# A change to a kernel

A Trainium2 kernel in Tile. Each change is traced through the code before it is run; then its result is given, and at the end why.

## The inputs

From the reference program:

~~~python
D_MODEL = 1024
BATCH = 1
SEQ = 512
DEPTH = 1
GRID_W = 64
CTX_LEN = 256
N_ADA = 6
DIFF_HEADS = 8
DIFF_DH = 64
Q_W = 2 * DIFF_HEADS * DIFF_DH
K_W = 2 * DIFF_HEADS * DIFF_DH
V_W = DIFF_HEADS * 2 * DIFF_DH
ATTN_OUT = V_W
Q_BLK = 128
ROPE_BASE = 10000.0
SGU_CHUNK = 128
SGU_GROUPS = 8
SGU_W = 1024
SGU_GROUP_W = SGU_W // SGU_GROUPS
Z_W = 2 * SGU_W
GATE_W = 2 * D_MODEL
IN_W = Q_W + K_W + V_W + Z_W + GATE_W
PEER_HEADS = 8
PEER_N_KEYS = 128
PEER_N_EXPERTS = PEER_N_KEYS * PEER_N_KEYS
PEER_TOPK = 16
PEER_PK_DIM = 128
PEER_Q_DIM = 2 * PEER_PK_DIM
PEER_BLK = 128
RMS_EPS = 1e-6
DEPTH_2 = 2
N_MIXERS = 2
RWKV_HEAD = 64
RWKV_HEADS = D_MODEL // RWKV_HEAD
DECAY_LORA = 64
AAA_LORA = 64
MV_LORA = 32
GATE_LORA = 160
GN_EPS = 64e-5
N_RWKV_BRANCHES = 6
ATT_HEADS = 16
QK_HEAD = 64
V_HEAD = 64
Q_LORA = 256
KV_LORA = 128
IDX_HEADS = 8
IDX_DIM = 64
TOPK_MAX = 256
Q_BLOCK = 128
DSA_IN = Q_LORA + KV_LORA + IDX_DIM + IDX_HEADS
REL_BUCKETS = 32
REL_MAX_DIST = 128
def setup_inputs(seed=0):
    out = dict(first_inputs(seed))
    for name, value in second_inputs(seed + 1).items():
        if name != "x":
            out[name + "_2"] = value
    return out
def setup_inputs(seed=0):
    import zlib
    import numpy as np
    out = dict(_drawn_inputs(seed))
    spreads = {}
    factors = {'g_pre_mix': 4.968,
     'g_post_mix': 6.045,
     'g_post_ffn': 8.0,
     'b_gate': 8.0,
     'lambda_q1': 4.087,
     'lambda_q2': 8.0,
     'lambda_k2': 3.921,
     'subln_g': 7.364,
     'sgu_ln_g': 7.849,
     'sgu_ln_b': 7.892,
     'sgu_b': 7.763,
     'rwkv_w1_2': 5.348,
     'rwkv_w2_2': 5.242,
     'rwkv_a0_2': 5.475,
     'rwkv_k_k_2': 8.0,
     'rwkv_k_a_2': 5.014,
     'rwkv_lnx_g_2': 8.0,
     'rwkv_lnx_b_2': 8.0,
     'dsa_q_norm_g_2': 8.0,
     'dsa_kv_norm_g_2': 8.0,
     'dsa_kidx_g_2': 8.0,
     'dsa_kidx_b_2': 8.0,
     'ffn_conv_b_2': 5.959}
    for name, (base, spread) in spreads.items():
        noise = np.random.default_rng([zlib.crc32(name.encode()), seed]).standard_normal(out[name].shape)
        drawn = base * np.exp(spread * noise) if base else spread * noise
        out[name] = __import__('jax').numpy.asarray(drawn.astype(out[name].dtype))
    for name, factor in factors.items():
        out[name] = (out[name] * factor).astype(out[name].dtype)
    return out
~~~

## The kernel

This version passes the check below. Parts that the changes do not touch are left out, as marked.

~~~python
import math
from contextlib import ExitStack
import numpy as np
import concourse.bass as bass
import concourse.tile as tile
from concourse import mybir
F32 = mybir.dt.float32
F32R = mybir.dt.float32r
BF16 = mybir.dt.bfloat16
U32 = mybir.dt.uint32
AF = mybir.ActivationFunctionType
OP = mybir.AluOpType
# ... lines 13 to 214 left out
class Builder:
# ... lines 216 to 226 left out
    def split(self, src, hi, lo, he="act", le="dve"):
# ... lines 228 to 234 left out
        (nc.vector if le == "dve" else nc.gpsimd).tensor_tensor(lo, src, hi.bitcast(F32), op=OP.subtract)
# ... lines 236 to 392 left out
    def phase_in(self, cx):
# ... lines 394 to 400 left out
        with ExitStack() as c:
            sp = c.enter_context(self.pool(name="in_s", bufs=1))
            wp = c.enter_context(self.pool(name="in_w", bufs=3))
# ... lines 404 to 463 left out
        def context():
            for k in range(KT):
# ... lines 466 to 473 left out
                yield
        return context()
    def ada_rest(self, ctx):
# ... lines 477 to 489 left out
        yield
        for i in range(32):
# ... lines 492 to 494 left out
            yield
# ... lines 496 to 500 left out
        yield
# ... lines 502 to 513 left out
    def phase_proj(self, ctx):
# ... lines 515 to 521 left out
        with ExitStack() as c:
            tp = c.enter_context(self.pool(name="sg_t", bufs=2))
            pp = c.enter_context(self.pool(name="sg_p", bufs=2, space=PSUM))
            with ExitStack() as cz:
# ... lines 526 to 534 left out
                bg, cx = self.context
                for half in range(2):
                    slabs = [ws.get(), ws.get()]
                    for t in range(4):
# ... lines 539 to 541 left out
                        next(bg, None)
# ... lines 543 to 578 left out
            bg = self.ada_rest(c)
            for i in range(8):
                slab = ws.get()
                for m in range(2):
# ... lines 583 to 585 left out
                    next(bg, None)
                    if j % 2:
                        next(bg, None)
# ... lines 589 to 595 left out
            for i in range(4):
                slab = ws.get()
                for m in range(2):
# ... lines 599 to 601 left out
                    next(bg, None)
                    next(bg, None)
# ... lines 604 to 606 left out
            for _ in bg:
                pass
# ... lines 609 to 883 left out
    def to_t(self, tiles, scale, bias, hi, lo, tp):
        nc = self.nc
        for k in range(KT):
# ... lines 887 to 889 left out
            if scale is None:
                self.split(px, hi[:, k], lo[:, k])
            else:
                h = tp.tile([128, 512], F32, name="mga", tag="mga")
                nc.vector.tensor_scalar(h, px, scale[:, k:k + 1], bias[:, k:k + 1], op0=OP.mult, op1=OP.add)
                self.split(h, hi[:, k], lo[:, k], "act", "pool" if k % 2 else "dve")
    def phase_peer(self):
# ... lines 897 to 901 left out
        with ExitStack() as c:
# ... lines 903 to 962 left out
            def between():
                nonlocal spent, n
                n += 1
                while spent < total * (n - 24) / (8 * len(EARLY) - 24):
                    d = next(work, None)
# ... lines 968 to 978 left out
            for _ in work:
                pass
# ... lines 981 to 1088 left out
    def route(self, ctx, val, idx, ss, iota, pp):
# ... lines 1090 to 1098 left out
        def choose(t):
# ... lines 1100 to 1106 left out
            yield 0.6
            for h in range(8):
# ... lines 1109 to 1117 left out
                yield 2.0
# ... lines 1119 to 1127 left out
            yield 1.0
# ... lines 1129 to 1132 left out
            yield 0.6
# ... lines 1134 to 1136 left out
            for a in range(2):
                for h in range(0, 8, 2):
# ... lines 1139 to 1145 left out
                    yield 1.2
            for p in pend:
                reduce(*p)
            yield 1.2
# ... lines 1150 to 1155 left out
            yield 0.5
# ... lines 1157 to 1161 left out
                blocks[q // 8] = gp.tile([128, 128, 32], F32, name="gs", tag="gs")
            gs = blocks[q // 8]
            pg = pp.tile([128, 4, 128], F32, name="psc", tag="psc")
            for r in range(4):
                nc.tensor.matmul(pg[:, r], ob[:, r], oa[:, r], start=True, stop=True)
            nc.scalar.copy(gs[:, :, q % 8 * 4:q % 8 * 4 + 4].rearrange("p i t -> p t i"), pg)
            if q % 8 == 7:
                nc.sync.dma_start(out=self.d_g[q // 8], in_=blocks.pop(q // 8))
        def spread(q):
            tt = tts[q // 32]
            k = q % 32 * 4
            oa = op_.tile([128, 4, 128], F32, name="oa", tag="oa")
            ob = op_.tile([128, 4, 128], F32, name="ob", tag="ob")
            V.tensor_tensor(oa, iota.unsqueeze(1).to_broadcast([128, 4, 128]), tt[:, 0, k:k + 4].unsqueeze(2).to_broadcast([128, 4, 128]), op=OP.is_equal)
            for r in range(4):
                V.tensor_scalar(ob[:, r], iota, tt[:, 1, k + r:k + r + 1], tt[:, 2, k + r:k + r + 1], op0=OP.is_equal, op1=OP.mult)
            queue.append((q, oa, ob))
            if len(queue) > 2:
                place()
        def steps():
            yield from choose(0)
            for t in range(4):
                nxt = choose(t + 1) if t < 3 else iter(())
                debt = 0.0
                for q in range(32 * t, 32 * t + 32):
                    spread(q)
                    yield 1.65
                    debt += choice / 30
                    while debt > 0:
                        d = next(nxt, None)
                        if d is None:
                            break
                        debt -= d
                        yield d
                yield from nxt
            while queue:
                place()
                yield 0.9
        choice = 0.6 + 16.0 + 1.6 + 8 * 1.2 + 1.2 + 0.5
        return steps(), 4 * choice + 128 * 1.65 + 1.8
    def phase_rwkv(self, d_src, d_dst):
        nc, A = self.nc, self.A
        dt = self.dram.tile
        self.d_r = dt([8, 128, 512], F32, name="d_r")
        self.d_p = dt([8, 128, 520], F32, name="d_p")
        self.d_pi = dt([8, 128, 512], F32, name="d_pi")
        self.d_a = dt([8, 128, 512], F32, name="d_a")
        self.d_gt = dt([4, 128, 1024], F32, name="d_gt")
        self.d_rv = dt([4, 128, 1024], F32, name="d_rv")
        self.d_l1 = dt([8, 128, 8, 128], F32, name="d_l1")
        self.d_l2 = dt([8, 128, 8, 128], F32, name="d_l2")
        self.d_bk = dt([8, 128, 8, 128], F32, name="d_bk")
        self.d_rt = dt([8, 128, 8, 64], F32, name="d_rt")
        self.d_u = dt([16, 8, 64, 64], F32, name="d_u")
        self.d_y = dt([16, 8, 64, 64], F32, name="d_y")
        with ExitStack() as c:
            rp = c.enter_context(self.pool("rw_c"))
            rwc = rp.tile([128, A["rwc"].shape[1]], F32, name="rwc")
            nc.sync.dma_start(out=rwc, in_=A["rwc"])
            pc = rp.tile([128, 8, 8], F32, name="pc")
            bon = rp.tile([128, 4, 16], F32, name="bon")
            with ExitStack() as c2:
                self.acc_pool(c2)
                self.rwkv_prep(c2, rwc, pc, bon)
            self.right.close()
            with ExitStack() as c2:
                self.acc_pool(c2, 2)
                self.rwkv_chain(c2, rwc, pc, bon, d_src, d_dst)
    def rwkv_prep(self, c, rwc, pc, bon):
        nc, A, ws = self.nc, self.A, self.ws
        V, G, S_ = nc.vector, nc.gpsimd, nc.scalar
        mask = rwc[:, 0:128].rearrange("p (a t) -> p a t", a=2)
        bo = rwc[:, 384:512]
        acc = lambda: self.acc.tile([128, 512], F32, name="acc", tag="acc")
        sp = c.enter_context(self.pool("rg_s"))
        oka = sp.tile([128, 8], F32, name="oka")
        mixall = self.cols[:, COLS["mix0"][0]:COLS["mix5"][1]].rearrange("p (a k) -> p a k", a=6)
        V.tensor_scalar(oka, self.colv("k_a"), -1.0, 1.0, op0=OP.mult, op1=OP.add)
        xp = c.enter_context(self.pool("rg_x", 8))
        for t in range(2, 4):
# ... lines 1242 to 1249 stand in the diff
                    h = xp.tile([128, 512], F32R, name="xmh", tag="xmh")
                    l = xp.tile([128, 512], F32R, name="xml", tag="xml")
                    f = tmp(k)
                    fs.append(f)
                    V.scalar_tensor_tensor(f, xx[:, k], mixall[:, i, k:k + 1], xT[:, k], op0=OP.mult, op1=OP.add)
                    S_.copy(h, f)
                    out.append((h, l))
# ... lines 1257 to 1262 stand in the diff
            l = slab[1].rearrange("p (k c) -> p k c", k=KT)
            cs = slice(m * 128, m * 128 + 128)
            for k in range(KT):
                self.mm3(ps, (h[:, k, cs], l[:, k, cs]), x[k], first and k == 0, last and k == KT - 1)
        with ExitStack() as c2:
            lp = c2.enter_context(self.pool("rl_s"))
            lt = c2.enter_context(self.pool("rl_t", 2))
            e0 = lp.tile([128, 520], F32, name="e0")
# ... lines 1271 to 1277 stand in the diff
            gl = lp.tile([128, 2, 512], F32R, name="gl")
            slab = ws.get()
            ps = acc()
            gt(slab, 0, mixed(3, in_w), ps, True, False)
            gt(slab, 1, mixed(4, in_w), ps, False, True)
            x = mixed(5, in_w)
            u = lt.tile([128, 512], F32, name="lu", tag="lu")
            S_.activation(u[0:64], ps[0:64], AF.Tanh)
            S_.copy(u[64:128], ps[64:128])
            self.split(u, uh, ul)
            slab = ws.get()
# ... lines 1289 to 1304 stand in the diff
                    o = lt.tile([128, 512], F32, name="lo", tag="P" if j % 2 else "lo")
                    S_.activation(o, ps, AF.Sigmoid, bias=self.colv("a0")[:, j - 8:j - 7])
                    S_.dma_start(out=self.d_a[j - 8], in_=o)
            slab = ws.get()
            for t in range(4):
                for half in range(2):
                    o = lt.tile([128, 512], F32, name="go", tag="P" if half else "lo")
                    ps = acc()
                    for m in range(2):
                        cs = slice(m * 1024 + half * 512, m * 1024 + half * 512 + 512)
                        ts_ = slice(t * 128, t * 128 + 128)
                        self.mm3(ps, (gh[:, m, ts_], gl[:, m, ts_]), (slab[0][:, cs], slab[1][:, cs]), m == 0, m == 1)
                    S_.copy(o, ps)
                    S_.dma_start(out=self.d_gt[t, :, half * 512:half * 512 + 512], in_=o)
            def products(j):
                wp = lt.tile([128, 8, 65], F32, name="wp", tag="lu")
                G.memset(wp[:, :, 0:1], 0.0)
                S_.activation(wp[:, :, 1:65], wsig[:, j].rearrange("p (c t) -> p c t", c=8), AF.Exp, scale=-math.exp(-0.5))
                P = lt.tile([128, 8, 65], F32, name="P", tag="P")
                V.tensor_tensor_scan(P.rearrange("p c t -> p (c t)"), wp.rearrange("p c t -> p (c t)"), e0, 0.0, op0=OP.mult, op1=OP.add)
                nc.sync.dma_start(out=self.d_p[j], in_=P.rearrange("p c t -> p (c t)"))
                G.tensor_scalar(pc[:, j], P[:, :, 64], 1.0, 0.0, op0=OP.mult, op1=OP.add)
                Pi = wsig[:, j]
                V.reciprocal(Pi.rearrange("p (c t) -> p c t", c=8), P[:, :, 1:65])
                nc.sync.dma_start(out=self.d_pi[j], in_=Pi)
            ws.lo_eng = "pool"
            for q in range(4):
                slab = ws.get()
                for m in range(2):
                    products(2 * q + m)
# ... lines 1335 to 1341 stand in the diff
        halves = ((0, slice(0, 64)), (1, slice(64, 128)))
        c8 = lambda a: a.rearrange("p (c t) -> p c t", c=8)
        with ExitStack() as c2:
            lp = c2.enter_context(self.pool("rp_l", 2))
            bp = c2.enter_context(self.pool("rp_b"))
            pp = c2.enter_context(self.pool("rp_p", 2, space=PSUM))
            ar = bp.tile([128, 2, 2, 8, 64], F32, name="ar")
            G.memset(ar, 0.0)
            st = {}
            def front(j):
                r = lp.tile([128, 512], F32, name="rj", tag="rj")
                a = bp.tile([128, 512], F32, name="aj", tag="aj")
                P = lp.tile([128, 8, 65], F32, name="P", tag="P")
                Pi = lp.tile([128, 8, 64], F32, name="Pi", tag="Pi")
                nc.sync.dma_start(out=P.rearrange("p c t -> p (c t)"), in_=self.d_p[j])
                nc.sync.dma_start(out=r, in_=self.d_r[j])
                nc.sync.dma_start(out=Pi.rearrange("p c t -> p (c t)"), in_=self.d_pi[j])
                nc.sync.dma_start(out=a, in_=self.d_a[j])
                st[j] = [r, a, P, Pi]
            f2 = lambda a: a.rearrange("p a t -> p (a t)")
            def scores(j):
                bk = st[j][4]
                la = bp.tile([128, 8, 2, 64], F32, name="la", tag="la")
                l2 = bp.tile([128, 8, 2, 64], F32, name="l2", tag="l2")
                st[j] += [la, l2]
                for q in range(4):
                    ps = pp.tile([128, 512], F32, name="rps", tag="rps")
                    for i in range(2):
                        for hp in range(2):
                            nc.tensor.matmul(ps[:, i * 256 + hp * 128:i * 256 + hp * 128 + 128], f2(bk[:, 2 * q + i, hp:hp + 2]),
                                             ar[:, hp, :, 2 * q + i], start=True, stop=True)
                    pv = ps.rearrange("p (x a t) -> p x a t", x=4, a=2)
                    for a_, dst in ((0, la), (1, l2)):
                        V.tensor_tensor(dst[:, 2 * q:2 * q + 2].rearrange("p c h t -> p (c h) t"), pv[:, :, a_],
                                        mask[:, a_].unsqueeze(1).to_broadcast([128, 4, 64]), op=OP.mult)
            def spill(j):
                r, a, P, Pi, bk, la, l2 = st.pop(j)
                bkn = bp.tile([128, 8, 2, 64], F32, name="bkn", tag="bkn")
                for hp, rs in halves:
                    pt = pp.tile([128, 8, 64], F32, name="rpt", tag="rpt")
                    for i in range(8):
                        nc.tensor.transpose(pt[:, i], f2(bk[rs, i, hp:hp + 2]), self.ident[rs, rs])
                    S_.copy(bkn[:, :, hp], pt)
                    if hp == 0:
                        yield
                pb = acc()
                for t in range(4):
                    nc.tensor.matmul(pb[:, 2 * t:2 * t + 2], r[:, t * 128:t * 128 + 128], bo[:, 0:128:64], start=True, stop=True)
                S_.copy(bon[:, :, 2 * j:2 * j + 2], pb[:, 0:8].rearrange("p (t h) -> p t h", h=2))
                for hp, rs in halves:
                    nc.sync.dma_start(out=self.d_u[2 * j + hp].rearrange("c s t -> s c t"), in_=la[rs, :, hp])
                    ro = halves[1 - hp][1]
                    nc.sync.dma_start(out=self.d_l1[j, ro, :, 64 * hp:64 * hp + 64], in_=la[ro, :, hp])
                for d, t in ((self.d_l2, l2), (self.d_bk, bkn)):
                    nc.sync.dma_start(out=d[j].rearrange("p c x -> p (c x)"), in_=t.rearrange("p c h t -> p (c h t)"))
            front(0)
            for j in range(9):
                if j < 8:
                    if j % 2 == 0:
                        slab = ws.get()
                    r, a, P, Pi = st[j]
                    psk = acc()
                    gt(slab, j % 2, x, psk)
                    if j == 7:
                        x = mixed(2, lambda k: xx[:, k])
                    sq = bp.tile([128, 512], F32, name="sq", tag="sq")
                    kcol = self.colv("k_k")[:, j:j + 1]
                    S_.activation(sq, psk, AF.Square, scale=kcol)
                    kk = bp.tile([128, 512], F32, name="kk", tag="kk")
                    S_.activation(kk, psk, AF.Copy, scale=kcol)
                    f = bp.tile([128, 512], F32, name="f", tag="f")
                    G.tensor_scalar(f, a, self.colv("k_a")[:, j:j + 1], oka[:, j:j + 1], op0=OP.mult, op1=OP.add)
                if j > 0:
                    scores(j - 1)
                if j < 8:
                    pn = acc()
                    for t in range(4):
                        nc.tensor.matmul(pn[:, 2 * t:2 * t + 2], sq[:, t * 128:t * 128 + 128], bo[:, 0:128:64], start=True, stop=True)
                    rn = lp.tile([128, 8], F32, name="rn", tag="rn")
                    S_.activation(rn, pn[:, 0:8], AF.Sqrt)
# ... lines 1422 to 1424 left out
                if j > 0:
                    sp_ = spill(j - 1)
                    next(sp_)
# ... lines 1428 to 1431 left out
                if j > 0:
                    next(sp_, None)
                if j < 8:
# ... lines 1435 to 1441 left out
                    for hp, rs in halves:
                        V.scalar_tensor_tensor(ar[rs, hp, 0], c8(kk)[rs], -1.0, P[rs, :, 0:64], op0=OP.mult, op1=OP.mult)
                        nc.sync.dma_start(out=self.d_l1[j, rs, :, 64 * hp:64 * hp + 64], in_=ar[rs, hp, 0])
                    for hp, rs in halves:
                        G.tensor_tensor(ar[rs, hp, 1], c8(r)[rs], P[rs, :, 1:65], op=OP.mult)
# ... lines 1447 to 1451 left out
        with ExitStack() as c2:
# ... lines 1453 to 1456 left out
            tmp = bp.tile([128, 4 * 225], F32, name="tmp")
# ... lines 1458 to 1460 left out
            def solve():
                G.memset(Y, 0.0)
                G.memset(Y[:, 0:4096:65], 1.0)
                for s in range(14, -1, -1):
                    n = 15 - s
                    pr = tmp[:, 0:4 * n * n].rearrange("p (b t u) -> p b t u", b=4, t=n)
# ... lines 1467 to 1487 left out
    def rwkv_chain(self, c, rwc, pc, bon, d_src, d_dst):
# ... lines 1489 to 1530 left out
        def levels(ci):
# ... lines 1532 to 1543 left out
            for q in range(2):
# ... lines 1545 to 1548 left out
                yield 1
            for q in range(2):
                S_.copy(T2[:, cs[q]], mm(UM, W, q))
                yield 1
            for q in range(2):
                p = mm(Y, T2, q)
                yield 1
# ... lines 1556 to 1558 left out
                yield 1
            for q in range(2):
                S_.copy(T2[:, cs[q]], mm(U, W, q))
                yield 1
            for q in range(2):
                p = mm(T2, Y, q)
                V.tensor_tensor(Y[:, cs[q]], Y[:, cs[q]], p, op=OP.add)
                yield 1
        def read(ci, d, pY):
            L1, L2, BK, RT, R1, R2 = d
            ts_ = slice(64 * (ci % 2), 64 * (ci % 2) + 64)
            for q in range(4):
# ... lines 1571 to 1575 left out
                yield 1
        def output(t, pY):
# ... lines 1578 to 1595 left out
            for i in range(2):
# ... lines 1597 to 1600 left out
                yield 0
                yield 0
            for i in range(2):
                V.tensor_reduce(s[:, 1, h8[i]], hv(sq[:, e[i]]), axis=AX.X, op=OP.add)
                S_.activation(s[:, 1, h8[i]], s[:, 1, h8[i]], AF.Sqrt, bias=egn, scale=1.0 / 64)
                yield 0
            for i in range(2):
                V.reciprocal(s[:, 2, h8[i]], s[:, 1, h8[i]])
                V.tensor_tensor(hv(y[:, e[i]]), hv(y[:, e[i]]), bc(s[:, 2, h8[i]]), op=OP.mult)
                yield 0
            for i in range(2):
                V.tensor_tensor(y[:, e[i]], y[:, e[i]], g[:, e[i]], op=OP.mult)
                yield 0
                V.tensor_tensor(y[:, e[i]], y[:, e[i]], v[:, e[i]], op=OP.add)
                yield 0
            if t == 0:
                slabs.extend(ws.get() for _ in range(4))
            oh = op_.tile([128, 8, 128], F32R, name="ohh", tag="ohh")
            ol = op_.tile([128, 8, 128], F32R, name="ohl", tag="ohl")
            for q in range(2):
# ... lines 1621 to 1625 left out
                yield 1
            pos = [self.acc.tile([128, 512], F32, name="acc", tag="acc") for _ in range(2)]
            for kh, half in ((0, 0), (0, 1), (1, 0), (1, 1)):
                for k in range(4 * kh, 4 * kh + 4):
                    w = [a.rearrange("p (k c) -> p k c", k=4)[:, k % 4] for a in slabs[2 * half + kh]]
                    self.mm3(pos[half], (oh[:, k], ol[:, k]), w, k == 0, k == KT - 1)
                    if k % 2:
                        yield 1
# ... lines 1634 to 1638 left out
            yield 0
            yield from self.ln_tile(op_, x, lg, lb)
            nc.sync.dma_start(out=d_dst[t], in_=x)
        def work(gens, n):
            while gens and n > 0:
                g = gens.pop(0)
                v = next(g, None)
# ... lines 1646 to 1656 left out
        for _ in levels(0):
            pass
        first = ws.ng
        bg = []
        for ci in range(8):
# ... lines 1662 to 1668 left out
            bg = lv + bg
# ... lines 1670 to 1679 left out
            work(bg, ns)
# ... lines 1681 to 1685 left out
            work(bg, ns)
# ... lines 1687 to 1702 left out
            bg.insert(0, rd)
            must = lv + [rd]
            while any(g in bg for g in must):
                work(bg, 1)
            if ci % 2:
                bg.append(output(ci // 2, pY))
        while bg:
            work(bg, 1)
        ws.ahead = 2
    def ln_tile(self, sp, x, lg, lb):
# ... lines 1713 to 1719 left out
        yield 0
        for i in range(2):
            e = slice(512 * i, 512 * i + 512)
            nc.vector.tensor_scalar(x[:, e], x[:, e], mv[:, 0:1], rs, op0=OP.subtract, op1=OP.mult)
            yield 0
            nc.vector.tensor_tensor(x[:, e], x[:, e], lg[:, e], op=OP.mult)
            nc.gpsimd.tensor_tensor(x[:, e], x[:, e], lb[:, e], op=OP.add)
            yield 0
# ... lines 1728 to 1774 left out
    def phase_ffn(self, i, d_src, d_dst):
        nc, tc, A, ws = self.nc, self.tc, self.A, self.ws
        V = nc.vector
        with ExitStack() as c:
# ... lines 1779 to 1817 left out
            for g in range(3):
                for _ in range((4, 8, 2)[g]):
# ... lines 1820 to 1837 left out
    def phase_dsa(self, d_src, d_dst):
# ... lines 1839 to 1847 left out
        with ExitStack() as c:
# ... lines 1849 to 1854 left out
            with ExitStack() as c1:
# ... lines 1856 to 1952 left out
                def select():
                    for i in range(1, 4):
# ... lines 1955 to 1965 left out
                        yield
                    for i in range(1, 4):
# ... lines 1968 to 1971 left out
                        for r in range(16):
# ... lines 1973 to 1975 left out
                            yield
                        V.tensor_tensor(wk, wk, sc, op=OP.is_equal)
                        V.tensor_scalar(negm[i], wk, -1.0e30, None, op0=OP.mult)
                        yield
                bg = select()
                for _ in range(3):
                    next(bg)
                w = ws.get()
                for j in range(8):
                    proj_t(w, j, d_q, 1024, 0.125)
                    for _ in range(3):
                        next(bg, None)
                w = ws.get()
                for j in range(8):
                    proj_t(w, j, d_k, 0)
                    for _ in range(3):
                        next(bg, None)
# ... lines 1993 to 1999 left out
                for _ in bg:
                    pass
# ... lines 2002 to 2079 left out
~~~

## The check

Each version is built for the chip and then run in the instruction-level simulator with its race detector on. The run must end, and the outputs must be finite and agree with the reference within bounds. A version can fail by a data race, a semaphore race, a deadlock, NaN or inf, wrong values, a read of memory that it has not written, or a refusal by the build. The simulator fills memory that was never written with NaN and refuses most reads of bytes that still belong to an earlier tile. Tile gives a tile its slot at its first write; tiles of one tag take their slots in the order in which the code first writes them, while other ready work may be reordered; a deadlock over slots is found when the kernel is built.

## Change 1, to the kernel above

~~~diff
--- before.py
+++ after.py
@@ -1242,8 +1242,7 @@
             self.shift_turn(t)
         self.late.close()
         xT, xx = self.xT, self.xx
-        def mixed(i, tmp):
-            out = []
+        def mixing(i, tmp, out):
             fs = []
             for k in range(KT + 1):
                 if k < KT:
@@ -1257,6 +1256,11 @@
                 if k > 0:
                     h, l = out[k - 1]
                     (V if k % 3 == 0 else G).tensor_tensor(l, fs[k - 1], h.bitcast(F32), op=OP.subtract)
+                yield
+        def mixed(i, tmp):
+            out = []
+            for _ in mixing(i, tmp, out):
+                pass
             return out
         def gt(slab, m, x, ps, first=True, last=True):
             h = slab[0].rearrange("p (k c) -> p k c", k=KT)
@@ -1271,7 +1275,6 @@
             nc.sync.dma_start(out=e0, in_=A["rwe"])
             wsig = lp.tile([128, 8, 512], F32, name="wsig")
             in_w = lambda k: wsig[:, k]
-            in_t = lambda k: lt.tile([128, 512], F32, name="xm", tag="P" if k % 2 else "lo")
             uh = lp.tile([128, 512], F32R, name="uh")
             ul = lp.tile([128, 512], F32R, name="ul")
             gh = lp.tile([128, 2, 512], F32R, name="gh")
@@ -1289,16 +1292,17 @@
             for m in range(2):
                 ps = acc()
                 gt(slab, m, x, ps)
-                if m:
-                    x = mixed(0, in_w)
                 u = lt.tile([128, 512], F32, name="lu", tag="lu")
                 S_.activation(u, ps, AF.Sigmoid)
                 self.split(u, gh[:, m], gl[:, m])
             slab = ws.get()
+            x = []
+            bg = mixing(0, lambda k: lt.tile([128, 512], F32, name="xm", tag="xm"), x)
             for j in range(16):
                 ps = acc()
                 cs = slice(j * 128, j * 128 + 128)
                 self.mm3(ps, (slab[0][:, cs], slab[1][:, cs]), (uh, ul), True, True)
+                next(bg, None)
                 if j < 8:
                     S_.activation(wsig[:, j], ps, AF.Sigmoid, bias=self.colv("w0")[:, j:j + 1])
                 else:
@@ -1335,7 +1339,7 @@
                     ps = acc()
                     gt(slab, m, x, ps)
                     if q == 3 and m:
-                        x = mixed(1, in_t)
+                        x = mixed(1, in_w)
                     o = lt.tile([128, 512], F32, name="lo", tag="lo")
                     S_.copy(o, ps)
                     S_.dma_start(out=self.d_r[2 * q + m], in_=o)
~~~

### Trace

1. The diff, hunk by hunk.
 - 1242: `mixed` is split into a generator `mixing(i, tmp, out)` and a wrapper.
 - 1256: a `yield` ends each of the KT+1 trips. The wrapper drains the generator and returns `out`.
 - 1271: `in_t` is removed (tags `P` and `lo` of `rl_t`).
 - 1289: `mixed(0, in_w)` leaves the `m` loop. `x = []` and `bg = mixing(0, ...)` use a new tag `xm` in `lt` (2 slots, [128,512] F32), and `next(bg, None)` runs in each of 16 trips.
 - 1335: `mixed(1, in_t)` becomes `mixed(1, in_w)`, with temporaries in `wsig[:, k]`.

2. Names. Does anything still call `in_t`? The calls are `mixed(3, in_w)`, `mixed(4, in_w)`, `mixed(5, in_w)`, `mixed(1, in_w)` and `mixed(2, lambda k: xx[:, k])`. The stretch inside the `rl_s` scope is printed in full, and the only user of `in_t` was replaced. Closed.

3. Trip count. KT is 1024/128 = 8, as `wsig[:, k]` and `k == KT - 1` imply, so the generator has 9 trips.
 - j=0: trip k=0 writes f0 and h0 and appends (h0, l0), with l0 not yet written.
 - j=1: f1 and h1, then l0 = f0 - h0.
 - j=4: f4 and h4, then l3.
 - j=7: f7 and h7, then l6.
 - j=8: only `k > 0` applies, and l7 is written.
 - j=9: the generator ends. j=10..15 give None.

 Is `x` complete before `gt(slab, m, x, ps)` in the q loop? All eight pairs exist in the same list object after j=8, and that loop is traced after j=15. Closed by passing `x` as `out`.

4. Old `x`. Does rebinding it starve a reader? Both `gt(slab, m, x, ps)` calls for mix 5 precede `x = []`. The loop of 16 reads only `slab` and `(uh, ul)`. No reader gets the empty list.

5. Slots of `xmh` and `xml`. The pool has 8 slots per tag. h0 of mix 0 needs the slot of mix 5's h0, whose last readers are the matmuls of m=1, traced earlier. Those matmuls need only the slab and an `acc` bank, nothing that mix 0 produces. No cycle arises.

6. Slots of `xm`. f0 and f1 take the two slots. f2 in trip 2 needs f0 released. f0's readers are `S_.copy(h, f)` in trip 0 and the subtract of l0 in trip 1, both before f2's write. f7 needs f5, last read in trip 6. At most two are live, so two slots suffice. The subtract of l(k-1) needs the `xml` slot of mix 5, freed as in step 5. No deadlock.

7. `wsig` during the LoRA loop. Formerly mix 0 put temporaries there before the sigmoids. Now could a sigmoid at j=0 overwrite a temporary that is still needed? Mix 0 no longer touches `wsig`. Mix 5's temporaries there have their last read in a subtract traced earlier, and Tile draws the write-after-read wait. Interleaving would have been wrong with `in_w`, because trip k+1 reads f(k) after the sigmoid of j=k. The `xm` tiles avoid exactly that.

8. `wsig` for mix 1. At q=3, m=1, `products(7)` has already been traced. It reads `wsig[:, 7]` in the Exp, rewrites it as `Pi` and sends `d_pi[7]` from it. Then `gt` runs, then `mixed(1, in_w)` writes `wsig[:, 0..7]`. Is any `Pi` still wanted? All eight `d_pi` DMAs precede the writes in program order, and each is a tracked reader of its slice. The DMA's completion semaphore is the required order, and Tile emits that wait. `front(j)` reads `d_pi` from DRAM, not `wsig`. Nothing later reads `wsig`; the mix 1 results are in `xp`, which belongs to `c` and outlives the scope. Closed.

9. Operands. `f` is an SBUF F32 [128,512] in both cases. `scalar_tensor_tensor` on V, `copy` on S_ and the subtract on V or G take only SBUF here, so the rule in the Trainium skill's "GPSIMD Engine Reference" that GpSimd has no PSUM access is kept. All start at partition 0, so the two-quadrant hazard does not arise.

10. Engine neighbours. On S_, each trip's copy precedes the sigmoid of the same j. It waits for V's `scalar_tensor_tensor` of `xx` and `xT`, which does not wait for that sigmoid. `acc` banks are drained by S_ in order. `mixed(2)` overwrites `xx` only at j=7 of the later loop, well after the mix 0 reads.

11. Space. `xm` adds 2 x 2048 = 4096 bytes per partition. The printed `rl_s` and `rl_t` tiles come to 30752 + 16512 = 47264 bytes. The next scope's `rp_l` and `rp_b` come to 47232 with `bk` counted at 6144, plus any tiles in left-out lines. The slab, `xT`/`xx` and constant pools are not printed, so the total cannot be formed. This stays a residual risk, not a finding.

12. Weighing. No ordering, value or lifetime fault was found. The riskiest new access is the write of `wsig[:, k]` by mix 1 over `Pi`, closed by `nc.sync.dma_start(out=self.d_pi[j], in_=Pi)` being traced earlier as a tracked reader. Only a refusal for lack of space remains possible. The forecast is a pass.

Verdict before the run: it passes the check (chance of passing: 87 in 100).

### Result

The version passed the check.

## Why change 1 passed

A near version produced NaN or inf:

~~~text
NonfiniteError: P_18272 has 5 nan elements, 0.48828125%
~~~

From that version to this one:

~~~diff
--- before.py
+++ after.py
@@ -1298,11 +1298,10 @@
             slab = ws.get()
             x = []
-            bg = mixing(0, in_w, x)
+            bg = mixing(0, lambda k: lt.tile([128, 512], F32, name="xm", tag="xm"), x)
             for j in range(16):
                 ps = acc()
                 cs = slice(j * 128, j * 128 + 128)
                 self.mm3(ps, (slab[0][:, cs], slab[1][:, cs]), (uh, ul), True, True)
-                if j > 6:
-                    next(bg, None)
+                next(bg, None)
                 if j < 8:
                     S_.activation(wsig[:, j], ps, AF.Sigmoid, bias=self.colv("w0")[:, j:j + 1])
~~~

The easiest break is the decay row `wsig`. `S_.activation(wsig[:, j], ps, AF.Sigmoid, ...)` fills it for j=0..7, and `products(j)` reads it only in the later q loop. Mix 0 now runs among those sigmoids, so its temporaries must live elsewhere. They do: `lt.tile([128, 512], F32, name="xm", tag="xm")`, two slots for at most two live temporaries.

The near version used `in_w` and began at j=7. Trip k=0 then wrote `wsig[:, 0]` after its sigmoid; trip 7, at j=14, wrote `wsig[:, 7]`. All eight rows held signed mix values. `AF.Exp` with `scale=-math.exp(-0.5)` turns a negative value into a factor above 1. Likely the scan overflowed, and inf met the zero from `G.memset(wp[:, :, 0:1], 0.0)`, giving NaN. The message's percentage means 1024 elements, which is 128 x 8, the size of `P[:, :, 64]` read for `pc`; that read is likely the one named.

Mix 1 may reuse `wsig`, because its writes follow `products(7)` and every `d_pi` DMA in the code, and Tile orders them. The deciding rule comes from the code: a value must survive until its last reader. Semaphores order such an overwrite and do not prevent it.

On a chip. No chip run of this version is shown, and a pass in the simulator leaves that open.

The trace in hindsight. The forecast was right. Step 7 decided it: mix 0 leaves `wsig` alone, and `in_w` with interleaving would be wrong. It describes the clash for a start at j=0, where a sigmoid overwrites a live temporary; the near version, starting at j=7, fails in the other direction, with temporaries over finished sigmoids. Steps 3, 6 and 8 close the pair count, the two `xm` slots and the reuse for mix 1. The byte sums of step 11 for `xm`, `rl_s` and `rl_t` recount correctly. Step 11 could not form the total because the slab and outer pools are not printed; the pass settles that doubt for the build.

To carry over. When a producer with scratch temporaries is interleaved with a loop that fills the same buffer, check both directions: scratch over finished values and results over live scratch, up to the last reader of each row.
